# Adaptive-norm block with two gated attention types, output projection and layer norm

A Trainium2 kernel in raw Bass, and a series of changes to it. Each change is traced through the code, then its result is given.

The kernel runs one stream of weight tiles through four engines: the sync engine loads them, the scalar engine writes a high float32r part into `WH`, the vector engine the remainder into `WL`, and the tensor engine multiplies them with the split activations `XH` and `XL`. After the modulation tiles come groups of eight tiles (`GT`); the scalar and vector engines work four tiles (`LEAD`) ahead of the tensor engine, and the sync engine loads the next group. Index scores, attention, gate modulation, gating and the residual are fitted in as inserts that run after a numbered step of a group on each engine. Only counting semaphores order the engines: `full`, `hi_done`, `lo_done` and `used` for the tiles, and one or more per insert, such as `rel_done`, `relu_done`, `acc_done`, `gw_in`, `gw_used`, `gs_done` and `mod_done`.

## The inputs

The reference program's inputs, by name, type and shape:

~~~text
x_prompt: float32 [1, 256, 4096]
x_sample: float32 [1, 32, 4096]
cache_a_k: float32 [1, 1, 512, 2, 128]
cache_a_v: float32 [1, 1, 512, 2, 128]
cache_a_kidx: float32 [1, 1, 512, 64]
cache_b_k: float32 [1, 1, 512, 8, 2, 128]
cache_b_v: float32 [1, 1, 512, 8, 256]
c_prompt: float32 [1, 4096]
c_sample: float32 [1, 4096]
w_ada: float32 [1, 4096, 12288]
b_ada: float32 [1, 12288]
w_in: float32 [1, 4096, 13904]
w_out: float32 [1, 4096, 4096]
lam_q1: float32 [1, 128]
lam_k1: float32 [1, 128]
lam_q2: float32 [1, 128]
lam_k2: float32 [1, 128]
subln_g: float32 [1, 256]
ln_g: float32 [1, 4096]
ln_b: float32 [1, 4096]
~~~

## The kernel

This version passes the check below. Parts that the changes do not touch are left out, as marked.

~~~python
from contextlib import ExitStack
import concourse.bass as bass
from concourse import mybir
F32 = mybir.dt.float32
F32R = mybir.dt.float32r
ALU = mybir.AluOpType
ACT = mybir.ActivationFunctionType
AX = mybir.AxisListType
P = 128
D = 4096
KC = D // P
NP, NSMP, PAST = 256, 32, 512
T = NP + NSMP
TT = NP // P
HD = 128
KVC = NP + PAST + NSMP
SK = PAST + NSMP
CB = PAST // P
H_A, H_B, H_IDX, D_IDX = 16, 8, 16, 64
TOPK_P, TOPK_S = min(256, NP // 4), min(256, SK // 4)
LAM_INIT = 0.2
ALPHA = 2.0 ** 0.25
EPS = 1e-5
FAR = 1e30
OUTCAST, TAKEN = -3.0e38, -3.4e38
QSCALE = HD ** -0.5
C_QA, C_KA, C_VA, C_GA = 0, 2048, 2304, 2560
C_QI, C_KI, C_WI = 4608, 5632, 5696
C_QB, C_KB, C_VB, C_GB = 5712, 7760, 9808, 11856
TW = 1024
KT = 4
GT = KC // KT
LEAD = 4
ADA_G = 2 * D // TW
GCG = D // 256
GLOAD0, GUSE0 = (5, 8, 10, 12, 14, 16, 18, 20), (7, 9, 11, 13, 15, 17, 19, 21)
GLOAD, GUSE = (0, 3, 6, 9, 12, 14, 16, 19), (2, 5, 8, 11, 13, 15, 18, 21)
QLOAD, QUSE = (0, 3), (2, 5)
QUADS = 4
SPLIT_STEPS = tuple(range(16, 32, 2))
GN = 2 * KT
N_ADA = ADA_G * KC
G_IDX, G_QI, G_KA, G_VA, G_QA, G_B = 0, 1, 5, 6, 7, 15
G_GATE = G_B + 3 * H_B
G_OUT = G_GATE + 2 * D // 512
G_END = G_OUT + D // 256
CH_A, CH_B, CH_OUT = 4, 7, 4
UA = H_A // 2
def build(nc, x_prompt, x_sample, cache_a_k, cache_a_v, cache_a_kidx, cache_b_k, cache_b_v, c_prompt,
          c_sample, w_ada, b_ada, w_in, w_out, lam_q1, lam_k1, lam_q2, lam_k2, subln_g, ln_g, ln_b,
          y_p, y_s, nak_p, nav_p, naki_p, nbk_p, nbv_p, nak_s, nav_s, naki_s, nbk_s, nbv_s):
    ctx = ExitStack()
    with ctx:
        def sb(name, shape, dt=F32):
            return ctx.enter_context(nc.sbuf_tensor(name, shape, dt))
        def sem(name):
            return ctx.enter_context(nc.semaphore(name))
        WS = sb("WS", [P, 4 * TW])
        WH = sb("WH", [P, 4 * TW], F32R)
        WL = sb("WL", [P, 4 * TW], F32R)
        XH = sb("XH", [P, KC, T], F32R)
        XL = sb("XL", [P, KC, T], F32R)
        O = sb("O", [P, KC, T])
        ATT = sb("ATT", [P, 12 * TW])
# ... lines 65 to 72 left out
        def att(n):
            o[0] += n
            return slice(o[0] - n, o[0])
# ... lines 76 to 83 left out
        DB, DA = ATT[:, DBs], ATT[:, DAs]
        KIC = v3(slice(KOs.start, KOs.start + 512), 4)
        KWN = v3(slice(ONs.start, ONs.start + 240), 3)
        WTI = ATT[:, ONs.start + 256:ONs.start + 256 + T]
        GX, GH = v3(slice(KCs.start, KCs.start + 2 * T), 2), v3(slice(KOs.start, KOs.start + 2 * T), 2)
        GW = ATT[:, DAs.start:DAs.start + TW].rearrange("p (k c) -> p k c", k=KT)
        GA = v3(slice(DAs.start + TW, DAs.start + TW + 512), 2)
        assert DAs.start + TW + 512 <= DBs.start and DAs.start >= 8 * TW
        WSb = ATT[:, 0:4 * TW]
        XST = ATT[:, 4 * TW:8 * TW]
        MROW = ATT[:, 8 * TW:9 * TW]
        o[0] = 9 * TW
        LAMV = v3(att(512), 4)
        CST, CT1 = v3(att(256), 2), v3(att(256), 2)
        SCF = sb("SCF", [P, KC, 2])[:, :, :]
        BT = sb("BT", [P, 3 * KC, 2])[:, :, :]
        ones = sb("ones", [P, 2])
        BST, SST = ATT[:, att(P)], ATT[:, att(P)]
        assert o[0] <= DBs.start
        SC = sb("SC", [P, KC, 4], F32R)
        WN = sb("WN", [P, 3, H_IDX])
        sel = small[0:4, 40:42]
        GS = small[:, 42:44]
        OB = O[:, H_A:KC, :].rearrange("p a b -> p (a b)")
        KI, QI = OB[:, 0:KVC], OB[:, KVC:KVC + 2 * T].rearrange("p (a b) -> p a b", a=2)
        RT = OB[:, KVC + 2 * T:KVC + 2 * T + 928]
        ACC = OB[:, KVC + 2 * T + 928:KVC + 2 * T + 2 * 928]
        MR = OB[:, KVC + 2 * T + 2 * 928:KVC + 2 * T + 3 * 928]
        R01 = ATT[:, 0:8 * TW].rearrange("p (t c) -> p t c", t=2)
        LNB = ATT[:, 8 * TW:12 * TW]
        OF = O[:, :, :].rearrange("p a b -> p (a b)")
        R2, LNG, YT = OF[:, 0:D], OF[:, D:2 * D], OF[:, 2 * D:2 * D + 2 * T].rearrange("p (a b) -> p a b", a=2)
        STA = OF[:, 2 * D + 2 * T:2 * D + 2 * T + 288].rearrange("p (t g s) -> p t g s", t=3, g=16)
        NM, SM, RS = small[:, 0:5], small[:, 5:10], small[:, 10:15]
        SQ, RN, TOP8 = small[:, 15:18], small[:, 18:21], small[:, 21:29]
        MV, RSTD, NMR = small[:, 32:38], small[:, 44:47], small[:, 47:50]
        CN = sb("CN", [P, 3, 3])
        M = [ctx.enter_context(nc.psum_tensor(f"M{i}", [P, 512], F32)) for i in range(2)]
        L = [ctx.enter_context(nc.psum_tensor(f"L{i}", [P, 512], F32)) for i in range(2)]
        S = ctx.enter_context(nc.psum_tensor("S", [P, 1024], F32))
        U = [ctx.enter_context(nc.psum_tensor(f"U{i}", [P, 512], F32)) for i in range(2)]
# ... lines 125 to 152 left out
        block = ctx.enter_context(nc.Block())
        def tile0(g):
            return N_ADA + GT * g
        def merge(*plans):
            return {t: (lambda t=t: [p[t]() for p in plans if t in p]) for p in plans for t in p}
        def in_head(i, steps, piece):
            return {s - GT * i: (lambda j=j: piece(j)) for j, s in enumerate(steps) if s // GT == i}
        def in_quad(i, steps, piece):
            return {s: (lambda j=2 * i + e: piece(j)) for e, s in enumerate(steps)}
        def products_of(eng, g, c):
            if c == 0:
                eng.wait_ge(main_done, g + 1)
            else:
                eng.wait_ge(used, tile0(g) + GT)
        @block.sync
        def _(sp):
            def load_ada(col, t):
                s = t % 8
                dst = WS[:, s * TW:(s + 1) * TW] if s < 4 else WSb[:, (s - 4) * TW:(s - 3) * TW]
                sp.dma_start(dst, w_ada[0][t * P:(t + 1) * P, bass.ds(col, TW)]).then_inc(full[s], 16)
# ... lines 173 to 182 left out
            def group(g, load):
                for t in range(GT):
                    sp.wait_ge(lo_done, tile0(g) + t + LEAD + 1)
                    load(t)
                    yield t
            def run(steps, inserts={}):
                for t in steps:
                    if t in inserts:
                        inserts[t]()
            def load_gate(cg, j, col):
                if isinstance(cg, int) and cg == 0 and j == 0:
                    sp.wait_ge(mx_done, UA)
                else:
                    sp.wait_ge(gw_used, GN * (GT * cg + j))
                src = w_ada[0].rearrange("(k p) n -> p k n", p=P)[:, j * KT:(j + 1) * KT, bass.ds(col, 256)]
                sp.dma_start(GW, src).then_inc(gw_in, 16)
# ... lines 199 to 252 left out
            def store_idx():
                sp.wait_ge(idx_out, 1)
                sp.dma_start(naki_p[0, 0].rearrange("(t p) c -> p t c", p=P), KWN[:, 0:TT, 0:D_IDX]).then_inc(st_i, 16)
                sp.dma_start(naki_s[0, 0], KWN[0:NSMP, 2, 0:D_IDX]).then_inc(st_i, 16)
# ... lines 257 to 268 left out
            def load_kc(h, col):
                src = cache_b_k[0, 0].rearrange("(b p) h m d -> p b (h m d)", p=P)
                sp.dma_start(KCb[:, :, :], src[:, :, bass.ds(col, 256)]).then_inc(kc_in, 16)
            def load_vc(h, col):
                sp.wait_ge(pv_done, UA + h)
                src = cache_b_v[0, 0].rearrange("(b p) h d -> p b (h d)", p=P)
                sp.dma_start(V[:, 2:6, :], src[:, :, bass.ds(col, 256)]).then_inc(vc_in, 16)
            run(group(G_B - 1, lambda t: load_w(w_in, t, C_KB)))
            def head(h):
                static = isinstance(h, int)
                last = static and h == H_B - 1
                col = h * 256 if static else sp.snap(h * 256)
                gcol = 2 * D + h * 256 if static else sp.snap(h * 256 + 2 * D)
                plan = [in_head(i, GLOAD0 if static and h == 0 else GLOAD, lambda j: load_gate(h, j, gcol)) for i in range(3)]
                run(group(G_B + 3 * h, lambda t: load_w(w_in, t, C_VB + h * 256)), merge({2: lambda: load_kc(h, col)}, plan[0]))
                run(group(G_B + 3 * h + 1, lambda t: load_w(w_in, t, C_QB + h * 256)), merge(
                    {2: lambda: store_rows(KO, flat(nbk_p), flat(nbk_s), col, st_k, natk_out, h + 2),
                     6: lambda: load_vc(h, col)}, plan[1]))
                run(group(G_B + 3 * h + 2, lambda t: load_w(w_in, t, C_GA if last else C_KB + 256 + h * 256)), merge(
                    {5: lambda: store_rows(V, flat(nbv_p), flat(nbv_s), col, st_v, natv_out, h + 2)}, plan[2]))
# ... lines 289 to 297 left out
            def rows_in():
                sp.wait_ge(gm_done, G_OUT - G_GATE)
                sp.wait_ge(ov_done, UA + H_B)
                sp.wait_ge(st_v, 32 * (H_B + 1))
                sp.wait_ge(st_k, 32 * (H_B + 1))
                sp.dma_start(R01, x_prompt[0].rearrange("(t p) c -> p t c", p=P)).then_inc(r_in, 16)
            def rows2_in():
                sp.wait_ge(split_lo, 2 * KC)
                sp.dma_start(R2[0:NSMP, :], x_sample[0]).then_inc(r2_in, 16)
                sp.dma_start(LNG, ln_g[0].partition_broadcast(P)).then_inc(lng_in, 16)
            def out_quad(q, i0=0, i1=4, plans=({}, {}, {}, {})):
                cg = H_B + QUADS + q
                gcol = 2 * D + 256 * cg if isinstance(q, int) else sp.snap(2 * D + 256 * cg)
                for i in range(i0, i1):
                    k = 4 * q + i
                    run(group(G_OUT + k, lambda t: load_w(w_out, t, 256 + k * 256)),
                        merge(in_quad(i, QLOAD, lambda j: load_gate(cg, j, gcol)), plans[i]))
# ... lines 315 to 336 left out
            def link(ins):
                n[0] += 1
                ins.then_inc(pch, 1)
                gp.wait_ge(pch, n[0])
# ... lines 341 to 385 left out
        def _(ac):
# ... lines 387 to 392 left out
            def ada_tile(g, t):
                n = g * KC + t
                ac.wait_ge(full[t % 8], 16 * (g * (KC // 8) + t // 8 + 1))
                if not (isinstance(g, int) and n < 4):
                    ac.wait_ge(used, n - 3)
                to_hi(n, t % 8, t % 4)
            def w_tile(g, t, width=256):
                n = tile0(g) + t
                ac.wait_ge(full[t % 4], IDX_EXTRA(g) + 16 * (N_ADA // 8 + g * 2 + t // 4 + 1))
                ac.wait_ge(used, n - 3)
                to_hi(n, t % 4, t % 4, width)
            def IDX_EXTRA(g):
                return 32
            def idx_tile(t):
                ac.wait_ge(full[t % 4], 16 * (N_ADA // 8) + 32 * (t // 4 + 1))
                ac.wait_ge(used, N_ADA + t - 3)
                to_hi(0, t % 4, t % 4, 144)
            ac.wait_ge(const_in, 16 * 8)
# ... lines 411 to 424 left out
            def ada_rows(g):
                ac.wait_ge(used, (g + 1) * KC)
                if not isinstance(g, int) or g > 0:
                    ac.wait_ge(mini_done, g)
                ac.activation(MROW[0:4, 0:512], M[0][0:4, :], ACT.Copy)
                ac.activation(MROW[0:4, 512:1024], M[1][0:4, :], ACT.Copy).then_inc(ada_free, 1)
            XSTEP = {**{2 + b: (0, b) for b in range(8)}, **{14 + b: (1, b) for b in range(8)},
# ... lines 432 to 460 left out
            ada_rows(ADA_G - 1)
            def split_x(k, base):
                ac.activation(XH[:, k, :], O[:, k, :], ACT.Copy).then_inc(split_hi, 1)
            def group(g, last=False, first=False):
                for t in range(GT):
                    if t + LEAD < GT:
                        idx_tile(t + LEAD) if first else w_tile(g, t + LEAD)
                    elif not last:
                        w_tile(g + 1, t + LEAD - GT)
                    yield t
            def run(steps, inserts={}):
                for t in steps:
                    if t in inserts:
                        inserts[t]()
# ... lines 475 to 480 left out
            def k_dst(c):
                return [(KTb[:, c, 0:NP], 0, NP, P), (KTb[:, c, NP + PAST:KVC], NP, T, P)]
# ... lines 483 to 485 left out
            evac_qi = lambda g: evac(g, [[(QI[:, 0, :], 0, T, P)], [(QI[:, 1, :], 0, T, P)]])
            def idx_heads(j, hh):
                m = 4 * j + hh
                ac.wait_ge(rel_done, m + 1)
                if not (isinstance(j, int) and m == 0):
                    ac.wait_ge(acc_done, m)
                ac.activation(RT[:, 0:384], L[hh % 2][:, 0:384], ACT.Relu)
                ac.activation(RT[0:NSMP, 384:928], S[0:NSMP, 0:SK], ACT.Relu).then_inc(relu_done, 1)
# ... lines 494 to 504 left out
            def idx_cache():
                ac.wait_ge(idx_done, 2)
                ac.activation(KI[:, NP:NP + PAST], U[1][:, :], ACT.Copy).then_inc(idx_out, 1)
            def kc_out(n):
                ac.wait_ge(kt_done, n + 1)
                ac.activation(KTb[:, 0, NP:NP + PAST], U[0][:, :], ACT.Copy)
                ac.activation(KTb[:, 1, NP:NP + PAST], U[1][:, :], ACT.Copy).then_inc(kt_out, 1)
            def nat(dst, last, done, out, n):
                ac.wait_ge(done, n)
                ac.activation(dst[:, 0:2, :], U[0][:, :].rearrange("p (t c) -> p t c", t=2), ACT.Copy)
                ac.activation(dst[0:NSMP, last, :], U[1][0:NSMP, 0:256], ACT.Copy).then_inc(out, 1)
            def nat_k(n):
                if not isinstance(n, int) or n > 1:
                    ac.wait_ge(st_k, 32 * n - 32)
                nat(KO, 2, natk_done, natk_out, n)
            def nat_v(n):
                if not isinstance(n, int) or n > 1:
                    ac.wait_ge(st_v, 32 * n - 32)
                nat(V, 6, natv_done, natv_out, n)
# ... lines 524 to 540 left out
                ac.activation(ON[:, 1, :], U[0][:, 256:512], ACT.Square, accum_out=SQ[:, 1:2])
                ac.activation(ON[0:32, 2, :], U[1][0:32, 0:256], ACT.Square, accum_out=SQ[0:32, 2:3]).then_inc(sq_done, 1)
            def o_norm(h):
                ac.wait_ge(rn_done, h + 1)
                ac.activation(ON[:, 0, :], U[0][:, 0:256], ACT.Copy, scale=RN[:, 0:1])
                ac.activation(ON[:, 1, :], U[0][:, 256:512], ACT.Copy, scale=RN[:, 1:2])
                ac.activation(ON[0:32, 2, :], U[1][0:32, 0:256], ACT.Copy, scale=RN[0:32, 2:3]).then_inc(on_done, 1)
            run(group(1), {1: idx_nat, 3: idx_cache, 5: lambda: kc_out(0), 6: lambda: evac_qi(1)})
            def idx_inserts(j):
                return {1: lambda: idx_heads(j, 0), 2: lambda: idx_heads(j, 1), 4: lambda: idx_heads(j, 2),
                        5: lambda: idx_heads(j, 3)}
            run(group(2), {**idx_inserts(0), 6: lambda: evac_qi(2)})
            with ac.Fori(1, 3) as j:
                run(group(2 + j), {**idx_inserts(j), 6: lambda: evac_qi(2 + j)})
            run(group(G_KA), {**idx_inserts(3), 6: lambda: evac_k(G_KA)})
            run(group(G_VA), {1: lambda: nat_k(1), 6: lambda: evac_v(G_VA)})
            run(group(G_QA), {1: lambda: nat_v(1), 6: lambda: evac_q(G_QA)})
            with ac.Fori(1, UA) as i:
                u = i - 1
                run(group(G_QA + i), {2: lambda: exps(u), 6: lambda: (pt_out(u, 2), evac_q(G_QA + i))})
            def head(g, h, attn, proj):
                u = UA + h - 1
                b = attn == "B"
                run(group(g), {1: (lambda: kc_out(h)) if b else (lambda: None), 5: lambda: exps(u),
                               6: (lambda: evac_k(g)) if proj else (lambda: gate_in(g))})
                run(group(g + 1), {1: (lambda: nat_k(h + 2)) if proj else (lambda: None),
                                   2: lambda: pt_out(u, 1 if b else 2),
                                   5: (lambda: squares(h - 1)) if b else (lambda: None),
                                   6: lambda: ((o_norm(h - 1) if b else None),
                                               (evac_v(g + 1) if proj else gate_in(g + 1)))})
                run(group(g + 2), {3: (lambda: nat_v(h + 2)) if proj else (lambda: None),
                                   6: (lambda: evac_q(g + 2)) if proj else (lambda: gate_in(g + 2))})
            def gate_in(g):
                j = g - G_GATE
                if not isinstance(j, int) or j > 0:
                    ac.wait_ge(gm_done, j)
                else:
                    ac.wait_ge(st_k, 32 * (H_B + 1))
                for c in range(2):
                    products_of(ac, g, c)
                    ac.activation(GX[:, c, :], M[c][:, 0:T], ACT.Copy).then_inc(main_free, 1)
                ac.wait_ge(main_free, 2 * g + 2)
                ac.activation(GH[:, :, :], GX[:, :, :], ACT.Tanh, scale=0.5).then_inc(gh_done, 1)
            head(G_B, 0, "A", True)
            with ac.Fori(1, H_B) as h:
                head(G_B + 3 * h, h, "B", True)
            head(G_GATE, H_B, "B", False)
            with ac.Fori(3, G_OUT - G_GATE) as j:
                run(group(G_GATE + j), {6: lambda: gate_in(G_GATE + j)})
            ac.wait_ge(used, tile0(G_OUT))
            ac.wait_ge(gm_done, G_OUT - G_GATE)
            for k in range(2 * KT):
                split_x(k, KC)
            for t in group(G_OUT):
                for k in range((t + 2) * KT, min((t + 3) * KT, KC)):
                    split_x(k, KC)
            with ac.Fori(1, G_END - G_OUT - 1) as k:
                run(group(G_OUT + k))
            run(group(G_END - 1, last=True))
            ac.wait_ge(nmr_done, 1)
            for j in range(3):
                rows = P if j < 2 else NSMP
                r = R01[:, j, :] if j < 2 else R2
                for f in range(2):
                    x = r[0:rows, f * 2048:(f + 1) * 2048]
                    ac.activation(x, x, ACT.Identity, bias=NMR[0:rows, j:j + 1], scale=RSTD[0:rows, j:j + 1]
                                  ).then_inc(ln_mid, 1)
        @block.vector
        def _(ve):
            def to_lo(n, s8, s, width=256):
                src = WS[:, s8 * TW:(s8 + 1) * TW] if s8 < 4 else WSb[:, (s8 - 4) * TW:(s8 - 3) * TW]
                hi, dst = WH[:, s * TW:(s + 1) * TW], WL[:, s * TW:(s + 1) * TW]
                if width < 256:
                    src, hi, dst = (a.rearrange("p (k c) -> p k c", k=KT)[:, :, 0:width] for a in (src, hi, dst))
                ve.wait_ge(hi_done, n + 1)
                ve.tensor_tensor(dst, src, hi.bitcast(F32), ALU.subtract).then_inc(lo_done, 1)
            base, k_ = [0], [0]
            def link(ins):
                k_[0] += 1
                ins.then_inc(vch, 1)
                ve.wait_ge(vch, base[0] + k_[0])
            def mark(ins):
                k_[0] += 1
                ins.then_inc(vch, 1)
            def settle():
                base[0], k_[0] = base[0] + k_[0], 0
# ... lines 627 to 685 left out
            for t in range(KC):
# ... lines 687 to 691 left out
                if t == 2:
                    mod_in(ADA_G - 2, KC - 8)
            def split_x(k, base_):
                ve.wait_ge(split_hi, base_ + k + 1)
                ve.tensor_tensor(XL[:, k, :], O[:, k, :], XH[:, k, :].bitcast(F32), ALU.subtract).then_inc(split_lo, 1)
            def group(g, last=False, first=False):
                for t in range(GT):
                    s = (t + LEAD) % 4
                    if t + LEAD < GT or not last:
                        to_lo(tile0(g) + t + LEAD, s, s, 144 if first and t + LEAD < GT else 256)
                    yield t
            def run(steps, inserts={}):
                for t in steps:
                    if t in inserts:
                        inserts[t]()
            def idx_heads(j, hh):
                m = 4 * j + hh
                ve.wait_ge(relu_done, m + 1)
                parts = (0, P, P, 0), (P, 3 * P, P, 1), (384, 928, NSMP, 2)
                for a, b, rows, t in parts:
                    w = WN[0:rows, t, bass.ds(m, 1)]
                    if isinstance(j, int) and m == 0:
                        i = ve.tensor_scalar(ACC[0:rows, a:b], RT[0:rows, a:b], w, None, ALU.mult)
                    else:
                        i = ve.scalar_tensor_tensor(ACC[0:rows, a:b], RT[0:rows, a:b], w, ACC[0:rows, a:b], ALU.mult, ALU.add)
                i.then_inc(acc_done, 1)
                ve.wait_ge(acc_done, m + 1)
# ... lines 719 to 760 left out
            def ob_out(h):
# ... lines 762 to 765 left out
                i.then_inc(ov_done, 1)
            def gate_sum(cg, j):
                m = GT * cg + j
                ve.wait_ge(gw_in, 16 * m + 16)
                if j == 0 and not (isinstance(cg, int) and cg == 0):
                    ve.wait_ge(gs_done, cg)
                for k in range(KT):
                    for r in range(2):
                        w, x, a = GW[:, k, :], SCF[:, KT * j + k, r:r + 1], GA[:, r, :]
                        if j == 0 and k == 0:
                            i = ve.tensor_scalar(a, w, x, None, ALU.mult)
                        else:
                            ve.wait_ge(gw_used, GN * m + 2 * k + r - 1)
                            i = ve.scalar_tensor_tensor(a, w, x, a, ALU.mult, ALU.add)
                        i.then_inc(gw_used, 1)
            def gate_mod(cg):
                ve.wait_ge(gs_done, cg + 1)
                ve.tensor_tensor(modT[:, bass.ds(2 * KC + 2 * cg, 2), :],
                                 S[:, 960:968].rearrange("p (c r x) -> p c r x", c=2, r=2)[:, :, :, 0],
                                 BT[:, bass.ds(2 * KC + 2 * cg, 2), :], ALU.add).then_inc(mod_done, 1)
            for t in group(0, first=True):
                if t in (4, 5):
                    for k in range((t + 2) * KT, (t + 3) * KT):
                        split_x(k, 0)
                if t == 2:
                    mod_in(ADA_G - 1, 2 * KC - 8)
            def wn():
                ve.wait_ge(idx_out, 1)
                ve.tensor_scalar(WN[:, 0:2, :], KWN[:, 0:2, 64:80], H_IDX ** -0.5, None, ALU.mult)
                link(ve.tensor_scalar(WN[0:NSMP, 2, :], KWN[0:NSMP, 2, 64:80], H_IDX ** -0.5, None, ALU.mult))
            run(group(1), {2: wn})
            def idx_inserts(j):
                return {1: lambda: idx_heads(j, 0), 2: lambda: idx_heads(j, 1), 4: lambda: idx_heads(j, 2),
                        5: lambda: idx_heads(j, 3)}
            run(group(2), idx_inserts(0))
            with ve.Fori(1, 3) as j:
                run(group(2 + j), idx_inserts(j))
            run(group(G_KA), idx_inserts(3))
            def first_copy():
                mark(ve.memset(ACC[0:64, 64:128], OUTCAST))
                link(ve.memset(ACC[0:64, P + 192:P + 256], OUTCAST))
                mark(ve.tensor_copy(MR[:, 0:384], ACC[:, 0:384]))
                link(ve.tensor_copy(MR[0:NSMP, 384:928], ACC[0:NSMP, 384:928]))
# ... lines 809 to 812 left out
            def topk(n):
                plan = [(0, P, P, 4)] * 2 + [(P, 3 * P, P, 3), (P, 3 * P, P, 3), (P, 3 * P, P, 2)] + \
                    [(384, 928, NSMP, 2)] * 8 + [(384, 928, NSMP, 1)]
                top8(*plan[n])
            assert TOPK_P == 64 and TOPK_S == 17 * 8
            def far_away():
                mark(ve.tensor_tensor(ACC[:, 0:384], ACC[:, 0:384], MR[:, 0:384], ALU.is_equal))
# ... lines 820 to 825 left out
            settle()
            b0 = base[0]
            with ve.Fori(1, UA) as i:
                u = i - 1
# ... lines 830 to 833 left out
            base[0] = b0 + (UA - 1) * CH_A
            def head(g, h, attn, proj):
                u = UA + h - 1
                b = attn == "B"
                sl = (slopeB, slopeB) if b else (slopeA, slopeAS)
                gi = (lambda g: (lambda: None)) if proj else (lambda g: (lambda: gate(g)))
                if proj:
                    plan = [in_head(i, GUSE if b else GUSE0, lambda j: gate_sum(h, j)) for i in range(3)]
                    plan[2] = merge(plan[2], {7: lambda: gate_mod(h)})
                else:
                    plan = [in_quad(i, QUSE, lambda j: gate_sum(H_B, j)) for i in range(3)]
                run(group(g), merge({3: lambda: s1(u, *sl), 6: lambda: s2(u, b), 7: gi(g)}, plan[0]))
                run(group(g + 1), merge({3: (lambda: at_out(h - 1)) if b else (lambda: None),
                                         5: (lambda: None) if b else (lambda: oa_out(u)), 7: gi(g + 1)}, plan[1]))
                run(group(g + 2), merge({1: (lambda: ob_out(h - 1)) if b else (lambda: None), 7: gi(g + 2)}, plan[2]))
            def gate(g):
                j = g - G_GATE
                ve.wait_ge(gh_done, j + 1)
                link(ve.scalar_tensor_tensor(GX, GH, 1.0, GX, ALU.add, ALU.mult))
                oc = O[:, bass.ds(2 * j, 2), :]
                ve.scalar_tensor_tensor(oc, GX, 0.5, oc, ALU.mult, ALU.mult).then_inc(gm_done, 1)
            head(G_B, 0, "A", True)
            settle()
            b0 = base[0]
            with ve.Fori(1, H_B) as h:
                base[0] = b0 + (h - 1) * CH_B
                head(G_B + 3 * h, h, "B", True)
                assert k_[0] == CH_B
                k_[0] = 0
            base[0] = b0 + (H_B - 1) * CH_B
            ve.wait_ge(ov_done, UA + H_B - 1)
            head(G_GATE, H_B, "B", False)
            ve.wait_ge(ov_done, UA + H_B)
            settle()
            b0 = base[0]
            def gates_quad(q, i0=0):
                cg = H_B + q
                for i in range(i0, 4):
                    j = 4 * q + i
                    run(group(G_GATE + j), merge(in_quad(i, QUSE, lambda t: gate_sum(cg, t)),
                                                 {6: lambda: gate_mod(cg)} if i == 3 else {},
                                                 {7: lambda: gate(G_GATE + j)}))
            gates_quad(0, 3)
            with ve.Fori(1, QUADS) as q:
                base[0] = b0 + (q - 1) * 4 + 1
                k_[0] = 0
                gates_quad(q)
                assert k_[0] == 4
            k_[0] = 0
            base[0] = b0 + G_OUT - G_GATE - 3
            def y_out(k):
                ve.wait_ge(mod_done, ADA_G + k + 1)
                for c in range(2):
                    products_of(ve, G_OUT + k, c)
                    if c == 0 and not (isinstance(k, int) and k == 0):
                        ve.wait_ge(yn_done, 2 * k)
                    for r, (a, b) in enumerate(((0, NP), (NP, T))):
                        i = ve.tensor_scalar(YT[:, c, a:b], M[c][:, a:b], modT[:, bass.ds(2 * KC + 2 * k + c, 1), r:r + 1].rearrange("p a b -> p (a b)"), None,
                                             ALU.mult)
                    i.then_inc(main_free, 1)
            def residual(k):
                for c in range(2):
                    ve.wait_ge(yn_done, 2 * k + c + 1)
                    cols = bass.ds(k * 256 + c * P, P)
                    mark(ve.scalar_tensor_tensor(R01[:, :, cols], R01[:, :, cols], ALPHA,
                                                 U[c][:, 0:256].rearrange("p (t c) -> p t c", t=2), ALU.mult, ALU.add))
                    ins = ve.scalar_tensor_tensor(R2[0:32, cols], R2[0:32, cols], ALPHA, U[c][0:32, 256:384], ALU.mult, ALU.add)
                    ins.then_inc(r_done, 1)
                ve.wait_ge(r_done, 2 * k + 2)
                mark(ve.memset(small[:, 56:57], 0.0))
                for t in range(3):
                    rows = P if t < 2 else NSMP
                    src = R01[:, t] if t < 2 else R2
                    ins = ve.bn_stats(STA[0:rows, t, bass.ds(k, 1), :].rearrange("p a b -> p (a b)"), src[0:rows, bass.ds(k * 256, 256)])
                mark(ins)
            ve.wait_ge(gm_done, G_OUT - G_GATE)
            for k in range(2 * KT):
                split_x(k, KC)
            plan = in_quad(0, QUSE, lambda j: gate_sum(H_B + QUADS, j))
            for t in group(G_OUT):
                for k in range((t + 2) * KT, min((t + 3) * KT, KC)):
                    split_x(k, KC)
                if t in plan:
                    plan[t]()
                if t == 6:
                    ve.wait_ge(split_lo, 2 * KC)
                    y_out(0)
            ve.wait_ge(r_in, 16)
            ve.wait_ge(r2_in, 16)
            b0 = base[0]
            def out_quad(q, i0=0):
                cg = H_B + QUADS + q
                for i in range(i0, 4):
                    k = 4 * q + i
                    base[0], k_[0] = b0 + (k - 1) * CH_OUT, 0
                    run(group(G_OUT + k, last=isinstance(k, int) and k == G_END - G_OUT - 1), merge(
                        in_quad(i, QUSE, lambda j: gate_sum(cg, j)), {3: lambda: residual(k - 1)},
                        {6: lambda: gate_mod(cg)} if i == 3 else {}, {6: lambda: y_out(k)}))
                    assert k_[0] == CH_OUT
            out_quad(0, 1)
            with ve.Fori(1, QUADS - 1) as q:
                out_quad(q)
            out_quad(QUADS - 1)
            kl = G_END - G_OUT - 1
            residual(kl)
            ve.wait_ge(vch, base[0] + k_[0])
            for t in range(3):
                rows = P if t < 2 else NSMP
# ... lines 942 to 957 left out
        def _(pe):
# ... lines 959 to 966 left out
            def ada_tile(n, t):
                pe.wait_ge(lo_done, n + 1)
                s = t % 4
                for c in range(2):
                    for w in (WH, WL):
                        i = pe.matmul(M[c][0:4, :], SC[:, t, :], w[:, s * TW + c * 512:s * TW + (c + 1) * 512],
                                      start=(t == 0 and w is WH), stop=(t == KC - 1 and w is WL))
                i.then_inc(used, 1)
            def mini(g):
                pe.wait_ge(ada_free, g + 1)
                if not isinstance(g, int) or g > 0:
                    pe.wait_ge(mod_done, g)
                for c in range(8):
                    i = pe.matmul(S[:, 2 * c:2 * c + 2], MROW[0:4, c * P:(c + 1) * P], sel, start=True, stop=True)
                i.then_inc(mini_done, 1)
# ... lines 982 to 993 left out
            XSTEP = {**{2 + b: (0, b) for b in range(8)}, **{14 + b: (1, b) for b in range(8)},
# ... lines 995 to 1006 left out
            def tile(g, t, split=None, idx=False):
                pe.wait_ge(lo_done, tile0(g) + t + 1)
                if split is not None:
                    pe.wait_ge(split_lo, split + (t + 1) * KT)
                s = (t % 4) * TW
                for c in range(2):
# ... lines 1013 to 1025 left out
                    if t == GT - 1 and c == 0:
                        i.then_inc(main_done, 1)
                i.then_inc(used, 1)
            def group(g, **kw):
                for t in range(GT):
                    tile(g, t, **kw)
                    yield t
            def run(steps, inserts={}):
                for t in steps:
                    if t in inserts:
                        inserts[t]()
# ... lines 1037 to 1049 left out
            def kc_turn(loaded, v, n):
                pe.wait_ge(loaded, v)
                if isinstance(n, int) and n == 0:
                    pe.wait_ge(idx_out, 2)
                else:
                    pe.wait_ge(natv_out, n + 1)
                for m in range(2):
                    for b in range(CB):
                        i = pe.transpose(U[m][:, b * P:(b + 1) * P], KCb[:, b, m * P:(m + 1) * P], ident[:, :])
                i.then_inc(kt_done, 1)
            def idx_heads(j, hh):
                m = 4 * j + hh
                r = slice(64 * (hh % 2), 64 * (hh % 2) + 64)
                if hh == 0:
                    pe.wait_ge(main_free, 4 + 2 * j)
                if isinstance(j, int) and m == 0:
                    pe.wait_ge(idx_out, 2)
                else:
                    pe.wait_ge(relu_done, m)
                q, c = QI[r, hh // 2, :], L[hh % 2]
                pe.matmul(c[:, 0:P], q[:, 0:P], KI[r, 0:P], start=True, stop=True)
                pe.matmul(c[:, P:3 * P], q[:, P:NP], KI[r, 0:NP], start=True, stop=True)
                pe.matmul(S[0:32, 0:512], q[:, NP:T], KI[r, NP:NP + 512], start=True, stop=True)
                pe.matmul(S[0:32, 512:SK], q[:, NP:T], KI[r, NP + 512:KVC], start=True, stop=True).then_inc(rel_done, 1)
            def nat(src, samp, done, n, free):
                free()
                for c in range(2):
                    for j in range(2):
                        pe.transpose(U[0][:, j * 256 + c * P:j * 256 + (c + 1) * P], src[:, c, j * P:(j + 1) * P], ident[:, :])
                    i = pe.transpose(U[1][0:32, c * P:(c + 1) * P], src[:, c, samp], ident[:, :])
                i.then_inc(done, 1)
# ... lines 1081 to 1114 left out
            def pv_a(u, gq, first=False):
                pe.wait_ge(pt_done, u + 1)
                if first:
                    pe.wait_ge(natv_out, 1)
                    pe.wait_ge(cva_in, 16)
                else:
                    pe.wait_ge(ov_done, u)
                e = slice(gq * P, (gq + 1) * P)
                pe.matmul(U[0][:, :], V[:, 0, e], PT, start=True, stop=False)
                pe.matmul(U[0][:, :].rearrange("p (m q) -> p m q", m=2)[:, :, P:NP], V[:, 1, e],
                          PT1.rearrange("p (m q) -> p m q", m=2), start=False, stop=True)
                for b in range(CB):
                    pe.matmul(U[1][:, 0:64], V[:, 2 + b, e], PTS[:, b, :], start=(b == 0), stop=False)
                pe.matmul(U[1][:, 0:64], V[0:32, 6, e], PTS[0:32, 4, :], start=False, stop=True).then_inc(pv_done, 1)
# ... lines 1129 to 1137 left out
            def o_turn(h):
                pe.wait_ge(on_done, h + 1)
                for c in range(2):
                    for j in range(2):
                        pe.transpose(L[c][:, j * P:(j + 1) * P], ON[:, j, c * P:(c + 1) * P], ident[:, :])
                    i = pe.transpose(L[c][:, NP:T], ON[0:32, 2, c * P:(c + 1) * P], ident[0:32, 0:32])
                i.then_inc(ot_done, 1)
            def gate_turn(cg):
                pe.wait_ge(gw_used, GN * GT * (cg + 1))
                pe.wait_ge(mod_done, ADA_G + cg)
                for c in range(2):
                    for r in range(2):
                        a = 960 + 2 * (2 * c + r)
                        i = pe.matmul(S[:, a:a + 2], GA[:, r, c * P:(c + 1) * P], ones[:, :], start=True, stop=True)
                i.then_inc(gs_done, 1)
            for t in group(0, split=0, idx=True):
                if t == 1:
                    mini(ADA_G - 1)
            run(group(1), {0: idx_nat, 2: idx_cache, 4: lambda: kc_turn(cka_in, 16, 0)})
            def idx_inserts(j):
                return {0: lambda: idx_heads(j, 0), 1: lambda: idx_heads(j, 1), 3: lambda: idx_heads(j, 2),
                        4: lambda: idx_heads(j, 3)}
            run(group(2), idx_inserts(0))
            with pe.Fori(1, 3) as j:
                run(group(2 + j), idx_inserts(j))
            run(group(G_KA), idx_inserts(3))
            def free_k(g, *more):
                def f():
                    pe.wait_ge(main_free, 2 * g + 2)
                    for s_, v in more:
                        pe.wait_ge(s_, v)
                return f
            run(group(G_VA), {0: lambda: nat(KTb, slice(NP + PAST, KVC), natk_done, 1, free_k(G_KA, (kt_out, 1)))})
            run(group(G_QA), {0: lambda: nat(VT, slice(NP, T), natv_done, 1, free_k(G_VA, (natk_out, 1)))})
            run(group(G_QA + 1), {0: lambda: logits_a(0, 0), 5: lambda: probs_turn(0, 2), 7: lambda: pv_a(0, 0, True)})
            for gq, (a, b) in enumerate(((2, 5), (5, UA))):
                with pe.Fori(a, b) as i:
                    u = i - 1
                    run(group(G_QA + i), {0: lambda: logits_a(u, gq), 5: lambda: probs_turn(u, 2),
                                          7: lambda: pv_a(u, gq)})
            def head(g, h, attn, proj):
                u = UA + h - 1
                b = attn == "B"
                ins = {0: lambda: kc_turn(kc_in, 16 * h, h), 2: lambda: logits_b(h - 1)} if b else \
                    {2: lambda: logits_a(u, 1)}
                run(group(g), ins)
                prev = (ov_done, UA + h - 1) if not b else (pt_done, u)
                run(group(g + 1), {
                    **({0: lambda: nat(KTb, slice(NP + PAST, KVC), natk_done, 1,
                                       free_k(g, (kt_out, h + 1) if b else (ov_done, UA - 1)))} if proj else {}),
                    1: lambda: probs_turn(u, 1 if b else 2),
                    4: (lambda: (pe.wait_ge(natk_out, h + 2) if proj else None, pv_b(h - 1))) if b else
                       (lambda: (pe.wait_ge(natk_out, 2), pv_a(u, 1)))})
                run(group(g + 2), {
                    **({0: lambda: o_turn(h - 1)} if b else {}),
                    **({6: lambda: gate_turn(h)} if proj else {}),
                    **({2: lambda: nat(VT, slice(NP, T), natv_done, 1,
                                       free_k(g + 1, (on_done, h) if b else (ov_done, UA)))} if proj else {})})
            head(G_B, 0, "A", True)
            with pe.Fori(1, H_B) as h:
                head(G_B + 3 * h, h, "B", True)
            head(G_GATE, H_B, "B", False)
            def gates_quad(q, i0=0):
                for i in range(i0, 4):
                    run(group(G_GATE + 4 * q + i), {6: lambda: gate_turn(H_B + q)} if i == 3 else {})
            gates_quad(0, 3)
            with pe.Fori(1, QUADS) as q:
                gates_quad(q)
            def y_turn(k):
                pe.wait_ge(main_free, 2 * (G_OUT + k) + 2)
                if not isinstance(k, int) or k > 0:
                    pe.wait_ge(r_done, 2 * k)
                else:
                    pe.wait_ge(on_done, H_B)
                for c in range(2):
                    for j in range(2):
                        pe.transpose(U[c][:, j * P:(j + 1) * P], YT[:, c, j * P:(j + 1) * P], ident[:, :])
                    pe.transpose(U[c][0:32, 256:384], YT[:, c, NP:T], ident[:, :]).then_inc(yn_done, 1)
            def out_quad(q, i0=0):
                for i in range(i0, 4):
                    k = 4 * q + i
                    run(group(G_OUT + k), {1: lambda: y_turn(k - 1),
                                           **({6: lambda: gate_turn(H_B + QUADS + q)} if i == 3 else {})})
            run(group(G_OUT, split=KC))
            out_quad(0, 1)
            with pe.Fori(1, QUADS) as q:
                out_quad(q)
            y_turn(G_END - G_OUT - 1)
INPUTS = ["x_prompt", "x_sample", "cache_a_k", "cache_a_v", "cache_a_kidx", "cache_b_k", "cache_b_v", "c_prompt",
          "c_sample", "w_ada", "b_ada", "w_in", "w_out", "lam_q1", "lam_k1", "lam_q2", "lam_k2", "subln_g", "ln_g",
          "ln_b"]
OUTPUTS = [(1, NP, D), (1, NSMP, D)] + [s for n in (NP, NSMP) for s in
           ((1, 1, n, 2, HD), (1, 1, n, 2, HD), (1, 1, n, D_IDX), (1, 1, n, H_B, 2, HD), (1, 1, n, H_B, 2 * HD))]
def kernel(**inputs):
    import numpy as np
    from concourse import bacc
    from concourse.bass_utils import run_bass_kernel_spmd
    nc = bacc.Bacc("TRN2", target_bir_lowering=False, num_devices=1)
    arrays, args = {}, []
    for name in INPUTS:
        a = np.ascontiguousarray(inputs[name])
        arrays[f"in_{name}"] = a
        args.append(nc.dram_tensor(f"in_{name}", a.shape, mybir.dt.from_np(a.dtype), kind="ExternalInput").ap())
    for i, shape in enumerate(OUTPUTS):
        args.append(nc.dram_tensor(f"out_{i}", shape, F32, kind="ExternalOutput").ap())
    build(nc, *args)
    r = run_bass_kernel_spmd(nc, [arrays], core_ids=[0])
    return tuple(r.results[0][f"out_{i}"] for i in range(len(OUTPUTS)))
~~~

## The check

Each version is built for the chip and then run in the instruction-level simulator with its race detector on. The run must end, and the outputs must be finite and agree with the reference within bounds. A version can fail by a data race (a PSUM bank conflict among them), a semaphore race, a deadlock, NaN or inf, wrong values, a read of memory that it has not written, or a refusal by the build. The simulator fills memory that was never written with NaN and refuses most reads of bytes that still belong to an earlier tile.

## Change 1, to the kernel above

~~~diff
--- before.py
+++ after.py
@@ -795,8 +795,8 @@
                 link(ve.tensor_scalar(WN[0:NSMP, 2, :], KWN[0:NSMP, 2, 64:80], H_IDX ** -0.5, None, ALU.mult))
             run(group(1), {2: wn})
             def idx_inserts(j):
-                return {1: lambda: idx_heads(j, 0), 2: lambda: idx_heads(j, 1), 4: lambda: idx_heads(j, 2),
-                        5: lambda: idx_heads(j, 3)}
+                return {1: lambda: idx_heads(j, 0), 3: lambda: idx_heads(j, 1), 5: lambda: idx_heads(j, 2),
+                        7: lambda: idx_heads(j, 3)}
             run(group(2), idx_inserts(0))
             with ve.Fori(1, 3) as j:
                 run(group(2 + j), idx_inserts(j))
@@ -866,7 +866,7 @@
             ve.wait_ge(ov_done, UA + H_B)
             settle()
             b0 = base[0]
-            def gates_quad(q, i0=0):
+            def gates_quad(q, i0=0, more={}):
                 cg = H_B + q
                 for i in range(i0, 4):
                     j = 4 * q + i
@@ -926,9 +926,10 @@
                 for i in range(i0, 4):
                     k = 4 * q + i
                     base[0], k_[0] = b0 + (k - 1) * CH_OUT, 0
-                    run(group(G_OUT + k, last=isinstance(k, int) and k == G_END - G_OUT - 1), merge(
+                    last = isinstance(k, int) and k == G_END - G_OUT - 1
+                    run(group(G_OUT + k, last=last), merge(
                         in_quad(i, QUSE, lambda j: gate_sum(cg, j)), {3: lambda: residual(k - 1)},
-                        {6: lambda: gate_mod(cg)} if i == 3 else {}, {6: lambda: y_out(k)}))
+                        {7: lambda: gate_mod(cg)} if i == 3 else {}, {7 if last else 6: lambda: y_out(k)}))
                     assert k_[0] == CH_OUT
             out_quad(0, 1)
             with ve.Fori(1, QUADS - 1) as q:
@@ -1199,7 +1200,7 @@
             head(G_GATE, H_B, "B", False)
             def gates_quad(q, i0=0):
                 for i in range(i0, 4):
-                    run(group(G_GATE + 4 * q + i), {6: lambda: gate_turn(H_B + q)} if i == 3 else {})
+                    run(group(G_GATE + 4 * q + i), {7: lambda: gate_turn(H_B + q)} if i == 3 else {})
             gates_quad(0, 3)
             with pe.Fori(1, QUADS) as q:
                 gates_quad(q)
@@ -1217,7 +1218,7 @@
                 for i in range(i0, 4):
                     k = 4 * q + i
                     run(group(G_OUT + k), {1: lambda: y_turn(k - 1),
-                                           **({6: lambda: gate_turn(H_B + QUADS + q)} if i == 3 else {})})
+                                           **({7: lambda: gate_turn(H_B + QUADS + q)} if i == 3 else {})})
             run(group(G_OUT, split=KC))
             out_quad(0, 1)
             with pe.Fori(1, QUADS) as q:
~~~

The change spreads the vector engine's `idx_heads` over steps 1, 3, 5 and 7, moves `gate_turn` to step 7 in both quad functions, and in `out_quad` moves `gate_mod` and the last `y_out` to step 7. Two things are to be checked: whether `gate_mod`, still at step 6 in `gates_quad`, can always receive `gs_done`, and whether the last `y_out` runs after the `gate_mod` it needs.

In `gates_quad` with `i == 3` the vector engine runs `gate_sum(cg, 6)` at step 2 and `gate_sum(cg, 7)` at step 5. Each sum adds 4 × 2 = 8 to `gw_used`, so after step 5 the count is 64(cg + 1), which `pe.wait_ge(gw_used, GN * GT * (cg + 1))` asks for. The other wait, `mod_done` at `ADA_G + cg`, is met by the `gate_mod` before. Tile 7 on the tensor engine waits for `lo_done` at `tile0(g) + 8`, raised at vector step 3. The tensor engine thus reaches `gate_turn` while the vector engine stands at step 6, and `gs_done` arrives.

The last group has k = 15 and cg = 8 + 4 + 3 = 15. `y_out(15)` waits for `mod_done` 8 + 16 = 24, the count that `gate_mod(15)` brings. Both sit at step 7, and `merge` calls its plans in argument order, `gate_mod` first. The other `y_out(k)` calls, still at step 6, ask for at most 23; k = 12, 13 and 14 use `gate_mod` calls made in groups 3, 7 and 11. No `y_out` waits for a later instruction of its own engine. The respaced vector `idx_heads` close no circle either: the scalar heads at steps 2, 4 and 5 need `acc_done` from vector steps 1, 3 and 5, which need the relus of scalar steps 1, 2 and 4 and a `w_tile` issued before the scalar insert that waits.

Verdict: it passes the check.

Result: the version passed the check.

## Change 2, to the kernel above

~~~diff
--- before.py
+++ after.py
@@ -33,8 +33,8 @@
 LEAD = 4
 ADA_G = 2 * D // TW
 GCG = D // 256
-GLOAD0, GUSE0 = (5, 8, 10, 12, 14, 16, 18, 20), (7, 9, 11, 13, 15, 17, 19, 21)
-GLOAD, GUSE = (0, 3, 6, 9, 12, 14, 16, 19), (2, 5, 8, 11, 13, 15, 18, 21)
+GLOAD0, GUSE0 = (4, 6, 8, 10, 12, 14, 16, 18), (6, 8, 10, 12, 14, 16, 18, 20)
+GLOAD, GUSE = (0, 3, 6, 9, 12, 14, 16, 19), (2, 5, 8, 11, 13, 15, 18, 20)
 QLOAD, QUSE = (0, 3), (2, 5)
 QUADS = 4
 SPLIT_STEPS = tuple(range(16, 32, 2))
~~~

The change starts the first head's gate loads and sums one step earlier and evenly spaced, and moves the last `gate_sum` of every head from step 21 to 20. Two things are to be checked: whether the first `load_gate` overwrites the `DA` area only after its last reader is done, and whether every `load_gate` that shares a step with the preceding `gate_sum` gets its `gw_used` count without a cycle.

`load_gate(0, 0)` carries its own guard, `sp.wait_ge(mx_done, UA)`, a count of 8. `GW` starts at `DAs.start`, and `gate_sum(0, 0)` writes `GA` only after `gw_in` reaches 16. The guard travels with the call from sync step 5 to step 4, so the order on the `DA` area is kept. Unit u = 7 has `s1`, `exps` and `s2` at steps 3, 5 and 6 of group `G_B`. That group converts only tiles 0 to 3 of the next one, loaded at sync steps 0 to 3, so the waiting sync engine does not hold it back.

In the first head, load j + 1 and sum j now share step 6 + 2j. The load waits for `gw_used` 8(j + 1). Sum j needs `gw_in` 16(j + 1), from a load two steps earlier, and its vector step needs a weight tile loaded four sync steps earlier. Neither depends on the sync step that waits. In later heads load 7 at step 19 follows sum 6 at step 18 and precedes sum 7 at step 20. These waits point to an earlier step or, in the first head, to a sum that needs nothing from the waiting step, so no circle forms.

Verdict: it passes the check.

Result: the version passed the check.

## Change 3, to the kernel above

~~~diff
--- before.py
+++ after.py
@@ -1155,8 +1155,8 @@
                     mini(ADA_G - 1)
             run(group(1), {0: idx_nat, 2: idx_cache, 4: lambda: kc_turn(cka_in, 16, 0)})
             def idx_inserts(j):
-                return {0: lambda: idx_heads(j, 0), 1: lambda: idx_heads(j, 1), 3: lambda: idx_heads(j, 2),
-                        4: lambda: idx_heads(j, 3)}
+                return {0: lambda: idx_heads(j, 0), 2: lambda: idx_heads(j, 1), 4: lambda: idx_heads(j, 2),
+                        6: lambda: idx_heads(j, 3)}
             run(group(2), idx_inserts(0))
             with pe.Fori(1, 3) as j:
                 run(group(2 + j), idx_inserts(j))
@@ -1190,7 +1190,7 @@
                        (lambda: (pe.wait_ge(natk_out, 2), pv_a(u, 1)))})
                 run(group(g + 2), {
                     **({0: lambda: o_turn(h - 1)} if b else {}),
-                    **({6: lambda: gate_turn(h)} if proj else {}),
+                    **({7: lambda: gate_turn(h)} if proj else {}),
                     **({2: lambda: nat(VT, slice(NP, T), natv_done, 1,
                                        free_k(g + 1, (on_done, h) if b else (ov_done, UA)))} if proj else {})})
             head(G_B, 0, "A", True)
~~~

The change moves the tensor engine's `idx_heads` from steps 0, 1, 3, 4 to 0, 2, 4, 6 and the heads' `gate_turn` from step 6 to 7. Two things are to be checked: whether `rel_done` from step 6 can reach the scalar engine's `idx_heads` at step 5 without a cycle, and whether `gate_turn` at step 7 can raise `gs_done` for `gate_mod` at step 7.

Head 3's matmuls stand at tensor step 6, and the scalar engine waits for their `rel_done` at step 5. To get there the tensor engine needs `lo_done` for tiles 5 and 6, raised at vector steps 1 and 2, and `relu_done` 3, raised by head 2 at scalar step 4. That head waits for tile 4, for the matmuls of tensor step 4 and for `acc_done` 2 from vector step 2. Tensor steps 2 and 4 need the relus of scalar steps 1 and 2. Nothing up to tensor step 6 needs a scalar step past 4, so step 5 is released. `rel_done` is on a head's last matmul, and the Trainium skill's TensorE page has matmuls complete in program order, so `evac_qi` at scalar step 6 finds `QI` read.

`gate_turn(h)` waits for `gw_used` 64(h + 1), complete after the sum at step 21, which is step 5 of that group. At vector step 7, `to_lo` needs scalar step 7, whose `w_tile` needs `used` from tile 7. Tile 7 precedes `gate_turn`. So `gate_turn` needs nothing from vector step 7, and `gs_done` reaches `gate_mod`.

Verdict: it passes the check.

Result: the version passed the check.

## Change 4, to the kernel above

~~~diff
--- before.py
+++ after.py
@@ -38,6 +38,8 @@
 QLOAD, QUSE = (0, 3), (2, 5)
 QUADS = 4
 SPLIT_STEPS = tuple(range(16, 32, 2))
+MIX1 = {t: range(2 * t, 2 * t + 2) for t in range(GT)}
+MIX2 = {**{t: range(16 + 3 * t, 19 + 3 * t) for t in range(4)}, 4: range(28, KC)}
 GN = 2 * KT
 N_ADA = ADA_G * KC
 G_IDX, G_QI, G_KA, G_VA, G_QA, G_B = 0, 1, 5, 6, 7, 15
@@ -547,8 +549,8 @@
                 ac.activation(ON[0:32, 2, :], U[1][0:32, 0:256], ACT.Copy, scale=RN[0:32, 2:3]).then_inc(on_done, 1)
             run(group(1), {1: idx_nat, 3: idx_cache, 5: lambda: kc_out(0), 6: lambda: evac_qi(1)})
             def idx_inserts(j):
-                return {1: lambda: idx_heads(j, 0), 2: lambda: idx_heads(j, 1), 4: lambda: idx_heads(j, 2),
-                        5: lambda: idx_heads(j, 3)}
+                return {1: lambda: idx_heads(j, 0), 3: lambda: idx_heads(j, 1), 5: lambda: idx_heads(j, 2),
+                        7: lambda: idx_heads(j, 3)}
             run(group(2), {**idx_inserts(0), 6: lambda: evac_qi(2)})
             with ac.Fori(1, 3) as j:
                 run(group(2 + j), {**idx_inserts(j), 6: lambda: evac_qi(2 + j)})
~~~

The change moves the scalar engine's `idx_heads` from steps 1, 2, 4, 5 to 1, 3, 5, 7 and adds the unused tables `MIX1` and `MIX2`. Two things are to be checked: whether `evac_qi` at step 6 overwrites `QI` only after the last `idx_heads` matmuls have read it, and whether the tensor engine's waits on `relu_done` and `w_tile`'s waits on `used` can all be met.

`QI` is read by the tensor engine's `idx_heads` matmuls at steps 0, 1, 3 and 4. `evac_qi` sits at scalar step 6, behind step 5 in the same stream. Group 2 is the first with these inserts, so `QI` is overwritten only if the scalar engine gets past step 5 there.

Tensor steps 1 and 3 wait for `relu_done` 1 and 2, from scalar steps 1 and 3; the `w_tile` calls there need tiles 1 and 3, which the tensor engine has already run. At tensor step 4, after tile 4, `pe.wait_ge(relu_done, m)` has m = 3 and needs head 2's relu. That relu now stands at scalar step 5, behind `w_tile(g + 1, t + LEAD - GT)` with n = `tile0(2)` + 9. Its `ac.wait_ge(used, n - 3)` asks for `tile0(2)` + 6, which includes tile 5. Tile 5 comes after the step 4 insert on the tensor engine, so `used` stays at `tile0(2)` + 5.

The tensor engine waits for the third relu, and the scalar engine waits for tile 5 before issuing it. The vector engine, at its own head 2, waits for the same relu. `evac_qi(2)` is never reached: the kernel deadlocks.

Verdict: it deadlocks.

Result: the version deadlocked.

~~~text
DeadlockException: Deadlock detected!
simulate(): machine quiescent with 45 timeline(s) still parked — deadlock:
  core 0 I-16662: parked on DeviceAcquire { device: Engine { engine: Pool, component: WAIT_STAGE }, role: OTHER, parts: DeviceParts { mask: 65535, mode: 0 } }
  core 0 I-2420: parked on SemWait { wait: SyncWait { sync_type: semaphore, id: 150, ant_name: Some("squares"), wait_mode: sem_ge_reg, wait_value: None, wait_reg: Some("Pool_tmp_2417") }, receive_overhead_ns: 35 }
  core 0 I-3278: parked on SemWait { wait: SyncWait { sync_type: semaphore, id: 110, ant_name: Some("tile_used"), wait_mode: sem_ge_imm, wait_value: Some(278), wait_reg: None }, receive_overhead_ns: 8 }
  core 0 I-3280: parked on DeviceAcquire { device: Engine { engine: Activation, component: WAIT_STAGE }, role: OTHER, parts: DeviceParts { mask: 65535, mode: 0 } }
[cut]
~~~
